# A change to a kernel

A Trainium2 kernel in raw Bass. Each change is traced through the code before it is run; then its result is given, and at the end why.

## The inputs

From the reference program:

~~~python
D_MODEL = 1024
BATCH = 1
SEQ = 512
DEPTH = 2
N_EVEN = (DEPTH + 1) // 2
N_ODD = DEPTH // 2
NSA_HEADS = 8
HEAD_DIM = 64
KV_GROUPS = 2
HEADS_PER_GROUP = NSA_HEADS // KV_GROUPS
N_BRANCH = 3
CMP_BLOCK = 32
CMP_STRIDE = 16
CMP_HIDDEN = 128
SEL_BLOCK = 64
SEL_TOPK = 8
WINDOW = 512
Q_BLOCK = 128
FORCE_BONUS = 1e4
NEG = -1e30
POOL_WIDTH = D_MODEL // 2
POOL_WINDOWS = (2, 4, 8, 16)
POOL_GROUPS = len(POOL_WINDOWS)
POOL_GROUP_DIM = POOL_WIDTH // POOL_GROUPS
NSA_WIDTH = NSA_HEADS * HEAD_DIM
KV_WIDTH = KV_GROUPS * HEAD_DIM
GATE_WIDTH = NSA_HEADS * N_BRANCH
IN_WIDTH = NSA_WIDTH + N_BRANCH * 2 * KV_WIDTH + GATE_WIDTH + POOL_WIDTH
MIX_WIDTH = NSA_WIDTH + POOL_WIDTH
CONV_WIDTH = 31
FFN_HIDDEN = -(-8 * D_MODEL // (3 * 256)) * 256
DEPTH_2 = 1
GLA_HEADS = 4
GLA_DK = 64
GLA_DV = 128
GLA_QK_DIM = GLA_HEADS * GLA_DK
GLA_V_DIM = GLA_HEADS * GLA_DV
GATE_RANK = 16
GATE_NORMALIZER = 16.0
CHUNK = 64
CONV_DIM = 512
CONV_WIDTH_2 = 3
IN_DIM = sum(IN_SPLITS)
def setup_inputs(seed=0):
    out = dict(first_inputs(seed))
    for name, value in second_inputs(seed + 1).items():
        if name != "x":
            out[name + "_2"] = value
    return out
def setup_inputs(seed=0):
    import zlib
    import numpy as np
    out = dict(_drawn_inputs(seed))
    spreads = {}
    factors = {'cmp_pos_k': 8.0,
     'conv_b_pw1': 3.768,
     'conv_ln_b': 4.489,
     'conv_b_pw2': 2.701,
     'b_gate_2': 3.8,
     'gn_g_2': 3.755,
     'ln3_g_2': 27.76}
    for name, (base, spread) in spreads.items():
        noise = np.random.default_rng([zlib.crc32(name.encode()), seed]).standard_normal(out[name].shape)
        drawn = base * np.exp(spread * noise) if base else spread * noise
        out[name] = __import__('jax').numpy.asarray(drawn.astype(out[name].dtype))
    for name, factor in factors.items():
        out[name] = (out[name] * factor).astype(out[name].dtype)
    return out
~~~

## The kernel

This version passes the check below. Parts that the changes do not touch are left out, as marked.

~~~python
from contextlib import ExitStack
import concourse.bass as bass
from concourse import mybir
F32 = mybir.dt.float32
F32R = mybir.dt.float32r
ALU = mybir.AluOpType
ACT = mybir.ActivationFunctionType
AXX = mybir.AxisListType.X
P = 128
S = 512
TB = S // P
D = 1024
KD = D // P
SLOT = 2048
NH, GR, HPG, DH = 8, 2, 4, 64
NCMP = 31
NCP = 32
FH = 2816
KF = FH // P
KHALF = KF // 2
# ... lines 21 to 27 stand in the diff
NCH = S // CH
GH, GDK, GDV = 4, 64, 128
LEVELS = (32, 16, 8, 4, 2, 1)
PHASES = [
    ("kvc", 1, 2), ("q", 2, 2), ("ck", 1, 1), ("ua", 1, 2), ("cv", 1, 1), ("gate", 1, 1), ("ub", 1, 2),
    ("kvs", 1, 2), ("kvw", 1, 2), ("pool", 1, 4), ("mix", 4, 2),
    ("up1", KF, 2), ("dn1", 16, 0.5), ("pw1", 8, 2), ("pw2", 4, 2), ("up2", KF, 2), ("dn2", 16, 0.5),
# ... lines 35 to 37 left out
N0, T0, F0 = {}, {}, {}
_n = _t = _f = 0
for _name, _c, _per in PHASES:
    N0[_name], T0[_name], F0[_name] = _n, _t, _f
# ... lines 42 to 47 left out
COL = {}
_c = 0
for _name, _k in PARAMS:
    COL[_name] = _c
    _c += _k
COL["conv_w_dw"] = P
# ... lines 54 to 59 stand in the diff
MIX, FFN1, CONVIN, LN, FFN2, FINAL, GLAIN, FFN3, PLE, OUT = range(10)
OFF = {3: 0, 2: 512, 0: 896, 1: 1024}
BOTH = P + CONV * KD
class Chain:
    def __init__(self, eng, sem):
        self.eng, self.sem, self.base, self.j = eng, sem, 0, 0
    def link(self, ins, behind=0):
        ins.then_inc(self.sem, 1)
        self.j += 1
        self.eng.wait_ge(self.sem, self.base + (self.j - behind))
    def loop(self, i, per, first=0):
        self.before = self.base + self.j
        self.base, self.j, self.per = i * per + (self.before - first * per), 0, per
    def done(self, count):
        assert self.j == self.per, self.j
        self.base, self.j = self.before + count * self.per, 0
def petaps(m):
    return PELAST if m == KD - 1 else PETAPS
def program(nc, t):
    ctx = ExitStack()
    with ctx:
        def sb(name, shape, dt=F32):
            return ctx.enter_context(nc.sbuf_tensor(name, shape, dt))
        sems = {}
        def sem(name):
            if name not in sems:
                sems[name] = ctx.enter_context(nc.semaphore(name))
            return sems[name]
# ... lines 88 to 97 left out
        ident = sb("ident", [P, P])
        par = sb("par", [P, 4 * P])
# ... lines 100 to 108 left out
        def region(parts):
            got = []
            with ExitStack() as r:
                for name, shape, dt in parts:
                    got.append(r.enter_context(nc.sbuf_tensor(name, shape, dt)))
            return got
        (q_hi, q_lo, k_hi, k_lo, vf, v_tm, cmp, g_tm, kbd, kbd_hi, kbd_lo, vbd, ghid, w2c, cvalid, pinv, up,
         wsum, dist, slopes, biast, s_sb, pt, acc, mx, nmx, sm, rec, rg, cmx, csm,
         ) = region([
# ... lines 118 to 139 left out
        gsig = t2[0:24, 0]
        cbias = s_sb[:, 1, 0:TB * 256].rearrange("p (b c) -> p b c", b=TB)
        c2 = acc[:, 0:2, :]
        cmpf = acc[:, 2:4, :].rearrange("p b c -> p (b c)")[:, 0:16 * 62].rearrange("p (k n) -> p k n", k=16)
        y_f = [t1[:, 0], t1[:, 1], t3[:, 0], t3[:, 1]]
# ... lines 145 to 155 stand in the diff
            ("q2", [P, 2, S], F32), ("k2", [P, 2, S], F32), ("v2f", [P, GH, S], F32),
            ("v2", [P, TB, GH * GDV], F32), ("gs", [P, GH, S], F32), ("cbt", [P, 4, S], F32),
            ("ccx", [P, 2, 2 + S], F32), ("at", [P, GH, S], F32), ("glr", [16, S], F32), ("wgu", [16, 256], F32),
            ("la", [P, 2 * S], F32), ("la2", [P, 2 * S], F32), ("scan1", [P, 2 * S], F32),
            ("bc", [P, 2 * S], F32), ("qkd", [P, 2, 2 * S], F32), ("glm", [P, len(LEVELS), CH], F32),
# ... lines 161 to 167 left out
        pf_hi, pf_lo = region([("pf_hi", [P, 2, S], F32R), ("pf_lo", [P, 2, S], F32R)])
        ps = [ctx.enter_context(nc.psum_tensor(f"ps{i}", [P, S], F32)) for i in range(8)]
# ... lines 170 to 172 left out
        panel_done, tile_done, bank_free = sem("panel_done"), sem("tile_done"), sem("bank_free")
# ... lines 174 to 177 left out
        def _(sp):
            def load(n, slot, halves):
                if not (isinstance(n, int) and n < 2):
                    sp.wait_ge(split_done, n - 1)
                for dst, src in halves:
                    sp.dma_start(dst, src).then_inc(raw_full[slot], 16)
            def slot8(s):
                return raw[:, s].rearrange("p (k j c) -> p k j c", k=KD, j=2)
            def cols256(w, c0, s):
                v = w.rearrange("(k p) n -> p k n", p=P)
                r = raw[:, s].rearrange("p (k c) -> p k c", k=KD)
                return [(r[:, 0:4, :], v[:, 0:4, c0]), (r[:, 4:8, :], v[:, 4:8, c0])]
            def pair(w, c0, c1, s):
                v = w.rearrange("(k p) n -> p k n", p=P)
                r = slot8(s)
                return [(r[:, :, 0, :], v[:, :, c0]), (r[:, :, 1, :], v[:, :, c1])]
# ... lines 194 to 197 left out
            def looped(name, count, halves):
                with sp.Fori(0, count // 2) as i:
                    for j in range(2):
                        n = N0[name] + j
                        load(2 * i + n, n % 2, halves(2 * i + j, n % 2))
            w = t["nsa_w_in"][0]
            first_w = cols256(w, bass.ds(512, 256), 0)
            sp.dma_start(par[:, 0:P], t["par"][:, 0:P]).then_inc(sem("gains_in"), 16)
            for half in range(2):
                sp.dma_start(*first_w[half]).then_inc(sem(f"w{half}_in"), 16)
                for c in (2 * half, 2 * half + 1):
                    sp.dma_start(x[:, 2 * c:2 * c + 2, :], t["x"][:, 2 * c:2 * c + 2, :]).then_inc(sem(f"x{c}_in"), 16)
            load(1, 1, cols256(w, bass.ds(0, 256), 1))
            sp.dma_start(par[:, P:], t["par"][:, P:]).then_inc(sem("par_in"), 16)
            sp.dma_start(ident[:, :], t["ident"]).then_inc(sem("ident_in"), 16)
            load(2, 0, cols256(w, bass.ds(256, 256), 0))
# ... lines 214 to 218 left out
            straight("ua", 1, lambda i, s: cols256(w, bass.ds(1304, 256), s))
# ... lines 220 to 223 left out
            straight("ub", 1, lambda i, s: cols256(w, bass.ds(1560, 256), s))
            for j, name in enumerate(("kvs", "kvw")):
                straight(name, 1, lambda i, s: cols256(w, bass.ds(768 + 256 * j, 256), s))
# ... lines 227 to 229 left out
            looped("mix", 4, lambda i, s: cols256(t["mix_w_out"][0], bass.ds(i * 256, 256), s))
            def ffn(up, dn, wg, wu, wd, off):
                looped(up, KF, lambda i, s: pair2(wg, bass.ds(i * 128, 128), wu, bass.ds(off + i * 128, 128), s))
# ... lines 233 to 235 left out
                with sp.Fori(0, KD) as m:
                    for h in range(2):
                        s = (n + h) % 2
                        load(2 * m + n + h, s, [
                            (r[s][:, 0:6, :], wdv[:, h, 0:6, bass.ds(m * P, P)]),
                            (r[s][:, 6:KHALF, :], wdv[:, h, 6:KHALF, bass.ds(m * P, P)])])
            def pair2(wa, c0, wb, c1, s):
                r = slot8(s)
                return [(r[:, :, 0, :], wa.rearrange("(k p) n -> p k n", p=P)[:, :, c0]),
# ... lines 245 to 252 stand in the diff
                (slot8(s)[:, a:a + 4, 0, 0:16], w2.rearrange("(k p) n -> p k n", p=P)[:, a:a + 4, 1536:1552])
                for a in (0, 4)])
            straight("qk2", 2, lambda i, s: cols256(w2, bass.ds(256 * i, 256), s))
            straight("v2", 2, lambda i, s: cols256(w2, bass.ds(512 + 256 * i, 256), s))
            straight("cb2", 2, lambda i, s: cols256(w2, bass.ds(1552 + 256 * i, 256), s))
            looped("ccx", 4, lambda i, s: pair(w2, bass.ds(i * 128 + 2064, 128), bass.ds(i * 128 + 2576, 128), s))
            straight("g2", 2, lambda i, s: cols256(w2, bass.ds(1024 + 256 * i, 256), s))
            looped("mix2", 4, lambda i, s: cols256(t["w_out_2"][0], bass.ds(i * 256, 256), s))
            ffn("up3", "dn3", t["w_gate_upffn_2"][0], t["w_gate_upffn_2"][0], t["w_down_2"][0], FH)
            def ple(i, s):
                r = raw[:, s, 0:1280].rearrange("p (k c) -> p k c", c=P)
                return [(r[:, 0:8], t["w_ple_gate_2"][0].rearrange("(k p) n -> p k n", p=P)[:, :, bass.ds(i * P, P)]),
                        (r[:, 8:10], t["w_ple_proj_2"][0].rearrange("(k p) n -> p k n", p=P)[:, :, bass.ds(i * P, P)])]
            looped("ple", 8, ple)
            for k in range(KD):
                sp.wait_ge(sem("y_ready"), k + 1)
                sp.dma_start(t["out"][:, k, :], x[:, k, :]).then_inc(sem("y_out"), 16)
            sp.wait_ge(sem("y_out"), 16 * KD)
        @block.gpsimd
        def _(pool):
# ... lines 273 to 277 left out
            for dst, src in ((w2c[:, 0], t["cmp_k_w2"][0]), (w2c[:, 1], t["cmp_v_w2"][0]), (cbias[:, :, :], t["cbias"]),
                             (cvalid[:, :, :], t["cvalid"]), (dist[:, :], t["dist"]), (slopes[:, :], t["slopes"]),
                             (pinv[:, :], t["pinv"])):
                pool.dma_start(dst, src).then_inc(sem("att_consts"), 16)
            pool.wait_ge(sem("att_consts"), 16 * 7)
            pool.wait_ge(sem("att_zero"), 1)
            own = Chain(pool, sem("pool_seq"))
            def biases_of(r):
                if r >= 2:
                    pool.wait_ge(sem("s_taken"), 3 * (2 * r - 2))
                for g in range(GR):
                    c = r + g * HPG
                    ins = pool.tensor_tensor(biases[r % 2][g], dist[:, :], slopes[:, c:c + 1].broadcast_to([P, S]),
# ... lines 291 to 294 left out
            for gi in range(4):
                pool.wait_ge(bank_free, T0["ua" if gi < 2 else "ub"] + gi % 2 + 5)
                src, lo, w = up[:, gi], 0, 2 << gi
                for lev in range(gi + 1):
                    step = 1 << lev
                    lo += step
                    dst = wsum[:, lev % 2]
                    own.link(pool.tensor_tensor(dst[:, lo:], src[:, lo:], src[:, lo - step:PPAD + S - step], ALU.add))
                    src = dst
                pool.tensor_scalar(src[:, PPAD + w:], src[:, PPAD + w:], 1.0 / w, None, ALU.mult)
                own.link(pool.tensor_tensor(src[:, PPAD:PPAD + w], src[:, PPAD:PPAD + w], pinv[:, 0:w], ALU.mult))
                pool.tensor_tensor(up[:, gi, PPAD:], src[:, PPAD:], up[:, gi, PPAD:], ALU.subtract)\
                    .then_inc(sem("d_ready"), 1)
# ... lines 308 to 316 stand in the diff
                    pool.wait_ge(sem("zc_ready"), m + 3)
                pool.wait_ge(sem("zsum_ready"), i + 1)
                pool.tensor_tensor(zsum[:, :].unsqueeze(1), zsum[:, :].unsqueeze(1), zc[:, m:m + 1, :], ALU.add)\
                    .then_inc(sem("zsum_ready"), 1)
                pool.wait_ge(sem("sq_ready"), 8 * LN + i + 1)
                pool.wait_ge(sem("sq_added"), 8 * LN + i)
                pool.tensor_tensor(sqacc[:, :], sqacc[:, :], sq[:, i % 2], ALU.add).then_inc(sem("sq_added"), 1)
            def diagonals(m):
                j = m % 2
                n = N0["pw1"] + m + 1
                pool.wait_ge(hi_done, n + 1)
                pool.wait_ge(split_done, n)
# ... lines 329 to 343 stand in the diff
                        .then_inc(sem("ln_pool"), 1)
                    pool.wait_ge(sem("ln_pool"), 1)
                    add_channels(KD - 3, 0)
                if m >= 2:
                    add_channels(m - 2 if m < KD - 1 else KD - 2, m - 1)
# ... lines 349 to 351 left out
            for k in range(OWN, KD):
                pool.tensor_tensor(zc[:, k:k + 1, :], zc[:, k:k + 1, :], mean[:, :].unsqueeze(1), ALU.subtract)\
# ... lines 354 to 362 left out
            def distance(lev):
# ... lines 364 to 369 left out
                ends = b3[:, :, last:last + 1].broadcast_to([P, 2 * S // (2 * m), 2 * m])
                pool.tensor_tensor(d3, *((b3, ends) if lev < len(LEVELS) else (ends, b3)), ALU.subtract)\
                    .then_inc(sem("dd_ready"), 1)
                pool.wait_ge(sem("dd_ready"), lev + 1)
            def short_conv(k):
                pool.wait_ge(sem("ccx_ready"), k + 1)
                for tap in range(3):
                    col = COL["conv_w_2"] + tap * 4 + k
                    own.link(pool.tensor_tensor(t3[:, min(tap, 1)], ccx[:, k % 2, tap:tap + S],
                                                par[:, col:col + 1].broadcast_to([P, S]), ALU.mult))
# ... lines 380 to 391 left out
            pool.wait_ge(panel_done, N0["dn3"] + 2)
            pool.dma_start(t3[:, :, :], t["p_2"]).then_inc(sem("p_in"), 16)
        @block.scalar
        def _(act):
            seq = Chain(act, sem("act_seq"))
            def hi(n, i=0, cols=SLOT):
                act.wait_ge(raw_full[n % 2], 32 * i + 32 * ((n + 1) // 2))
                if n >= 2:
                    act.wait_ge(panel_done, 2 * i + (n - 1))
                act.activation(whi[:, n % 2, 0:cols], raw[:, n % 2, 0:cols], ACT.Copy).then_inc(hi_done, 1)
            def square(q, k, src, kk=None):
                if q or k >= 2:
                    act.wait_ge(sem("sq_added"), k + (8 * q - 1))
                act.activation(sq[:, (k if kk is None else kk) % 2], src, ACT.Square).then_inc(sem("sq_ready"), 1)
            def cast(dst, src, name, scale=1.0):
                act.activation(dst, src, ACT.Copy, scale=scale).then_inc(sem(name), 1)
            def gain(q, k):
                return par[:, bass.ds(NORMS[q] + k, 1)]
            def root(q):
                act.wait_ge(sem("sumsq"), q + (0 if q > LN else 1))
                act.activation(rstd[:, :], ps[4][:, :], ACT.Sqrt, bias=(eps5 if q == LN else eps6)[:, :],
                               scale=1.0 / D).then_inc(sem("std_ready"), 1)
            def root_tokens(q):
                act.wait_ge(sem("sumsq"), q + (0 if q > LN else 1))
                act.activation(tok_rstd, ps[4][:, 0:TB], ACT.Sqrt, bias=(eps5 if q == LN else eps6)[:, :],
                               scale=1.0 / D).then_inc(sem("std_ready"), 1)
# ... lines 418 to 433 left out
            def compressed(j):
                act.wait_ge(sem("cmp_set"), j + 1)
                if j:
                    act.wait_ge(panel_done, N0["ck"] + 1)
# ... lines 438 to 487 left out
            act.wait_ge(panel_done, N0["kvw"] + 1)
# ... lines 489 to 507 left out
            def late(q, name, use, ahead=0):
                for i in range(4):
                    if i >= ahead:
                        hi(N0[name] + i + 1)
                    for k in (2 * i, 2 * i + 1):
# ... lines 513 to 517 left out
                        if k == KD - 1:
                            act.wait_ge(panel_done, N0[name] + 4)
                            cast(act_hi[:, k], x[:, k], f"xhi{q}", gain(q, k))
                        square(q, k, x[:, k])
            late(FFN1, "mix", 0)
            def ffn(f, q, up_, dn, qn):
                hi(N0[up_] + 1)
                root(q)
                def hidden(i, j, more):
# ... lines 527 to 529 left out
                    cast(hid_hi[:, bass.ds(2 * i + j, 1), :], t1[:, j], "hidden_hi")
# ... lines 531 to 537 left out
                with act.Fori(0, 2) as i:
                    for j in range(4):
# ... lines 540 to 542 left out
                        xk = x[:, bass.ds(4 * i + j, 1), :]
                        if qn == FINAL:
# ... lines 545 to 547 left out
                                               scale=gain(FINAL, 4 * i + j) if c else 1.0).then_inc(sem("sq_ready"), 1)
                            cast(act_hi[:, bass.ds(4 * i + j, 1), :], xk, f"xhi{GLAIN}",
                                 par[:, bass.ds(4 * i + (BOTH + j), 1)])
                        else:
                            square(qn, 4 * i + j, xk, j)
# ... lines 553 to 569 stand in the diff
                if m == KD - 1:
                    act.wait_ge(sem("ln_pe"), 1)
                    act.activation(mean[:, :], bank(T0["pw1"] + 12)[:, :], ACT.Copy).then_inc(sem("ln_act"), 1)
                    act.wait_ge(sem("ln_pool"), 1)
                    square(LN, KD - 3, zc[:, 0])
                if m >= 2:
                    act.wait_ge(sem("zc_ready"), m + 2)
                    square(LN, m - 2 if m < KD - 1 else KD - 2, zc[:, m - 1])
            hi(N0["pw2"] + 1)
            act.activation(spare, eps5[:, :], ACT.Sqrt)
            act.wait_ge(sem("zc_ready"), KD + 2)
            square(LN, KD - 1, zc[:, KD - 1])
            act.wait_ge(sem("ln_pe"), 2 + 1)
            act.activation(mean[:, :], ps[4][:, :], ACT.Copy).then_inc(sem("ln_act"), 1)
            act.wait_ge(sem("ln_dve"), 1 + 1)
            act.activation(tok_rstd, tok_rstd, ACT.Sqrt, bias=eps5[:, :]).then_inc(sem("std_ready"), 1)
            seq.link(act.activation(spare, eps5[:, :], ACT.Silu))
            for k in range(KD):
# ... lines 588 to 590 left out
                seq.link(act.activation(silu[k % 2][:, :], t1[:, k % 2], ACT.Silu,
                                        scale=par[:, COL["conv_ln_g"] + k:COL["conv_ln_g"] + k + 1],
                                        bias=par[:, COL["conv_ln_b"] + k:COL["conv_ln_b"] + k + 1]))
                cast(act_hi[:, k], silu[k % 2][:, :], "zhi")
            late(FFN2, "pw2", 1, 1)
# ... lines 596 to 598 left out
            act.activation(tok_first, ps[4][:, 0:TB], ACT.Sqrt, bias=eps6[:, :], scale=1.0 / D)\
                .then_inc(sem("std_ready"), 1)
            act.wait_ge(sem("second_sum"), 1)
            act.activation(tok_rstd, tok_sum, ACT.Sqrt, bias=eps6[:, :], scale=1.0 / D).then_inc(sem("std_ready"), 1)
# ... lines 603 to 652 left out
            act.wait_ge(panel_done, N0["ple"])
# ... lines 654 to 671 left out
        def _(pe):
            def mm3(out, lhs, rhs, start, stop):
                pe.matmul(out, lhs[0], rhs[0], start=start, stop=False)
                pe.matmul(out, lhs[0], rhs[1], start=False, stop=False)
                return pe.matmul(out, lhs[1], rhs[0], start=False, stop=stop)
# ... lines 677 to 681 left out
            def tile(T, i4, lhs, rhs, ks, sig, start=True, stop=True, act_wait=None, last=True):
                if start:
                    pe.wait_ge(bank_free, i4 + (T + 1))
                for k in ks:
                    if act_wait:
                        pe.wait_ge(*(act_wait(k) if callable(act_wait) else (sem(act_wait), k + 1)))
                    ins = mm3(bank(T)[:, :], lhs(k), rhs(k), start and k == ks[0], stop and k == ks[-1])
                if last:
                    ins.then_inc(sig, 1)
# ... lines 691 to 699 left out
            def first_panel(name, act_wait, mid=None):
# ... lines 701 to 703 left out
                for k in range(KD):
# ... lines 705 to 707 left out
                    for c in range(2):
                        ins = mm3(bank(T + c)[:, :], slot(n, k, 256, c * P), act_k(k), k == 0, k == KD - 1)
                        if k == KD - 1:
                            ins.then_inc(panel_done if c else tile_done, 1)
            def last_panel(name):
# ... lines 713 to 716 left out
                for k in range(KD):
                    mm3(bank(T + 1)[:, :], slot(n, k, 256, P), act_k(k), k == 0, k == KD - 1)\
                        .then_inc(sem("act_free") if k < KD - 1 else panel_done, 1)
# ... lines 720 to 727 left out
            def repeat_rstd(count, src=tok_rstd, dst=5):
                pe.wait_ge(sem("tok_inv"), count)
# ... lines 730 to 745 left out
            def compress(j, name):
# ... lines 747 to 754 left out
                ins.then_inc(panel_done, 1)
# ... lines 756 to 809 left out
            ins.then_inc(panel_done, 1)
# ... lines 811 to 841 left out
            def transposed(p, g):
                u = 2 * p + g
                pe.wait_ge(sem("p_ready"), u + 1)
                for kbs, bk, name, count in (((0,), 4, "pt_a", 2 * u - 1), ((1, 3), 5, "pt_v", u), ((2,), 6, "pt_a", 2 * u)):
                    if u:
                        pe.wait_ge(sem(name), count)
# ... lines 848 to 867 left out
            def pool_groups(gs):
                pe.wait_ge(split_done, n + 1)
                for gi in gs:
                    pe.wait_ge(sem("d_lo"), gi + 1)
                    mm3(ps[4 + gi][:, :], slot(n, gi, P), act_k(4 + gi), True, True)\
                        .then_inc(sem("pooled") if gi < 3 else panel_done, 1)
# ... lines 874 to 896 left out
            for k in range(4):
                for b in range(TB):
                    ins = pe.transpose(ps[4 + k][:, b * P:(b + 1) * P], acc[:, b, k * P:(k + 1) * P], ident[:, :])
# ... lines 900 to 905 left out
            def ffn(f, q, up_, dn):
# ... lines 907 to 912 left out
                with pe.Fori(0, 2) as i:
                    for j in range(4):
                        for h in range(2):
# ... lines 916 to 918 left out
                            tile(T + j, 4 * i, lambda k: slot(m, k, P),
                                 lambda k: (hid_hi[:, h * KHALF + k], hid_lo[:, h * KHALF + k]),
                                 range(KHALF), panel_done, start=h == 0, stop=h == 1)
            ffn(0, FFN1, "up1", "dn1")
            first_panel("pw1", f"act{CONVIN}", lambda: sumsq(CONVIN))
            panel2("pw1", 1)
# ... lines 925 to 939 stand in the diff
                panel2("pw1", m)
            pe.wait_ge(bank_free, T0["pw1"] + 14 + 4)
            pe.matmul(bank(T0["pw1"] + 12)[:, :], minus[:, :], z0_hi[:, :], start=True, stop=True)\
                .then_inc(sem("ln_pe"), 1)
            convolve(KD - 2)
            convolve(KD - 1)
            def add_tokens(out, src, start=False):
                for b in range(TB):
                    ins = pe.matmul(out[:, b:b + 1], src[:, b * P:(b + 1) * P], ones[:, 0:1],
                                    start=start and b == 0, stop=not start, skip_group_check=True)
                return ins
            offsets = bank(T0["pw1"] + 13)
            pe.wait_ge(sem("zsum_ready"), KD)
            add_tokens(offsets, zsum, True)
# ... lines 954 to 956 left out
            add_tokens(offsets, zc[:, KD - 1]).then_inc(sem("ln_pe"), 1)
# ... lines 958 to 960 left out
            for out in (ps[4], bank(T0["pw1"] + 12)):
                for b in range(TB):
                    ins = pe.matmul(out[:, b * P:(b + 1) * P], tok_first[:, b:b + 1].broadcast_to([P, P]), ident[:, :],
# ... lines 964 to 966 left out
            first_panel("pw2", "zlo")
            panel2("pw2", 1)
            panel2("pw2", 0, 1)
            last_panel("pw2")
# ... lines 971 to 973 left out
            tile(T0["glr"], 0, lambda k: slot(n, k), act_k, range(KD), panel_done, act_wait=f"act{GLAIN}")
# ... lines 975 to 1116 left out
        def _(ve):
# ... lines 1118 to 1123 left out
            def first(name, j, i=0):
                ve.wait_ge(tile_done, 2 * i + (F0[name] + j + 1))
                return bank(T0[name] + 2 * j)
            def second(name, j, i=0):
                ve.wait_ge(panel_done, 2 * i + (N0[name] + j + 1))
                return bank(T0[name] + 2 * j + 1)
            def scaled(dst, src, parts=slice(0, P)):
                ve.tensor_tensor(dst, src[parts, :], rstd[parts, :], ALU.mult).then_inc(bank_free, 1)
# ... lines 1132 to 1139 left out
            def low(dst, src, high, wait, count, sig, scale=None):
                ve.wait_ge(sem(wait), count)
                if scale is None:
                    ve.tensor_tensor(dst, src, high.bitcast(F32), ALU.subtract).then_inc(sem(sig), 1)
                else:
                    ve.scalar_tensor_tensor(out=dst, in0=src, scalar=scale, in1=high.bitcast(F32), op0=ALU.mult,
                                            op1=ALU.subtract).then_inc(sem(sig), 1)
# ... lines 1147 to 1152 left out
            def inv_tokens(q, count):
# ... lines 1154 to 1159 left out
                ve.wait_ge(sem("rstd_repeated"), count)
# ... lines 1161 to 1180 left out
            ve.wait_ge(sem("par_in"), 16)
# ... lines 1182 to 1188 left out
            def blocks(j):
                pos = par[:, COL["cmp_pos_v" if j else "cmp_pos_k"]:][:, 0:16]
                for g in range(GR):
                    for h in range(2):
                        src = c2[:, g, 16 * h:16 * h + 16 * NCMP].rearrange("p (n l b) -> p l n b", l=8, b=2)[:, :, :, 0]
# ... lines 1194 to 1199 left out
            def compressed_sum(j, name):
                out = bank(T0[name])
                ve.wait_ge(panel_done, N0[name] + 1)
# ... lines 1203 to 1212 left out
            for i in range(2):
                for c in range(2):
                    src = (second if c else first)("q", i)
# ... lines 1216 to 1250 left out
            ve.tensor_tensor(c3, c3, over(cmx[:, :]), ALU.subtract).then_inc(sem("cmp_dve"), 1)
            ve.wait_ge(panel_done, N0["gate"] + 1)
# ... lines 1253 to 1288 left out
            def copy_v(br, src):
                ve.wait_ge(sem("vT_ready"), br + 1)
                ve.tensor_copy(v_tm[:, br, :, :].rearrange("p k c -> p (k c)"), src[:, :]).then_inc(sem("v_copied"), 1)
# ... lines 1292 to 1344 left out
            def pooled(gi):
                ve.wait_ge(*((sem("pooled"), gi + 1) if gi < 3 else (panel_done, N0["pool"] + 1)))
# ... lines 1347 to 1380 left out
            def late(q, name, bias=None, ahead=0):
                for i in range(4):
                    if i >= ahead:
                        lo(N0[name] + i + 1)
                    for c in range(2):
                        k = 2 * i + c
                        src = (second if c else first)(name, i)
                        if bias is None:
                            ve.tensor_tensor(x[:, k], x[:, k], src[:, :], ALU.add).then_inc(bank_free, 1)
# ... lines 1390 to 1400 left out
            def ffn(f, q, up_, dn, qn):
# ... lines 1402 to 1420 left out
                if qn == FINAL:
                    ve.wait_ge(sem("hidden_lo"), KF * (f + 1))
                    ve.tensor_tensor(par[:, BOTH:BOTH + KD], par[:, NORMS[FINAL]:NORMS[FINAL] + KD],
                                     par[:, NORMS[GLAIN]:NORMS[GLAIN] + KD], ALU.mult)
                    seq.link(ve.memset(rstd[:, :], 0.0))
                with ve.Fori(0, 2) as i:
                    for j in range(4):
                        lo(N0[dn] + 2 * j + 1, 4 * i)
                        lo(N0[dn] + 2 * j + 2, 4 * i)
                        ve.wait_ge(panel_done, 8 * i + (N0[dn] + 2 * j + 2))
                        k = 4 * i + j
                        xk = x[:, bass.ds(k, 1), :]
                        ve.tensor_tensor(xk, xk, bank(T0[dn] + j)[:, :], ALU.add).then_inc(bank_free, 1)
                        kk = bass.ds(k, 1)
                        if qn == FINAL:
# ... lines 1436 to 1440 left out
                            low(act_lo[:, kk, :], xk, act_hi[:, kk, :], f"xhi{GLAIN}", k + 1, f"act{GLAIN}",
                                par[:, bass.ds(BOTH + k, 1)])
# ... lines 1443 to 1446 left out
            ve.tensor_scalar(minus[:, :], ones[:, :], -1.0 / P, None, ALU.mult)
            ve.memset(z[:, 0, 0:CPAD], 0.0).then_inc(sem("conv_done"), 2)
            ve.memset(z[:, 1, 0:CPAD], 0.0).then_inc(sem("zc_ready"), 2)
            inv(CONVIN)
            sums = (ps[4], ps[7])
            def gate_and_value(m):
                value, gate = first("pw1", m), bank(T0["pw1"] + 2 * m + 1)
                ve.tensor_tensor(value[:, :], value[:, :], rstd[:, :], ALU.mult).then_inc(sem("glu_value"), 1)
                ve.wait_ge(panel_done, N0["pw1"] + m + 1)
                ve.tensor_tensor(t2[:, m % 2], gate[:, :], rstd[:, :], ALU.mult).then_inc(sem("glu_gate"), 1)
            def glu(m):
# ... lines 1458 to 1463 stand in the diff
            def taps(m, which):
                j, start = m % 2, petaps(m)
                for tap in which:
                    zt, c, total = z[:, j, tap:tap + S], P + tap * KD + m, sums[(tap - start) % 2]
                    w = par[:, c:c + 1]
                    if tap == start:
                        b = COL["conv_b_dw"] + m
                        ve.tensor_scalar(total[:, :], zt, w, par[:, b:b + 1], ALU.mult, ALU.add).then_inc(bank_free, 2)
                        continue
                    if tap == start + 1:
                        ins = ve.tensor_scalar(total[:, :], zt, w, None, ALU.mult)
                    else:
                        if tap == start + 2:
                            ve.wait_ge(bank_free, T0["pw1"] + 2 * m + 6)
                        out = t1[:, j] if tap == CONV - 2 else total[:, :]
                        ins = ve.scalar_tensor_tensor(out=out, in0=zt, scalar=w, in1=total[:, :], op0=ALU.mult,
                                                      op1=ALU.add)
                    seq.link(ins, behind=int(tap < CONV - 1))
            def combine(m):
                ve.wait_ge(sem("conv_done"), m + 3)
                ve.tensor_tensor(zc[:, m], t1[:, m % 2], ps[5 + m % 2][:, :], ALU.add).then_inc(sem("zc_ready"), 1)
            middle, late_taps = CONV - 9, CONV - 4
            gate_and_value(0)
            for m in range(KD):
                glu(m)
                taps(m, range(petaps(m), middle))
                if m:
                    combine(m - 1)
                taps(m, range(middle, late_taps))
                if m < KD - 1:
                    gate_and_value(m + 1)
                taps(m, range(late_taps, CONV))
                last = sums[(CONV - 1 - petaps(m)) % 2]
                seq.link(ve.tensor_tensor(t1[:, m % 2], last[:, :], t1[:, m % 2], ALU.add))
# ... lines 1498 to 1500 left out
            ve.tensor_scalar(tok_first, offsets[:, 0:TB], 1.0 / D, None, ALU.mult).then_inc(sem("ln_dve"), 1)
# ... lines 1502 to 1504 left out
            ve.scalar_tensor_tensor(out=tok_rstd, in0=ps[5][:, 0:TB], scalar=1.0 / D, in1=tok_sum, op0=ALU.mult,
                                    op1=ALU.subtract).then_inc(sem("ln_dve"), 1)
# ... lines 1507 to 1514 left out
            for k in range(KD + 1):
                if k < KD:
# ... lines 1517 to 1520 left out
                    ve.tensor_tensor(t1[:, k % 2], zc[:, k], ps[7][:, :], ALU.mult).then_inc(sem("ln_scaled"), 1)
# ... lines 1522 to 1538 left out
            ve.wait_ge(panel_done, N0["glr"] + 1)
# ... lines 1540 to 1545 left out
            for i, dst in enumerate((q2, k2)):
# ... lines 1547 to 1555 left out
                for c in range(2):
                    src = (second if c else first)("qk2", i)
# ... lines 1558 to 1576 left out
            def add_level(lev):
                m = LEVELS[lev]
                for h in range(2):
# ... lines 1580 to 1584 left out
                    dst = at[:, 2 * h:2 * h + 2].rearrange("p a t -> p (a t)").rearrange(
# ... lines 1586 to 1589 left out
            def add_self(c):
                for half in range(2):
                    ve.wait_ge(sem("self_scores"), 2 * c + half + 1)
                    tmp, dst = t1[:, half, :], at[:, 2 * half + c]
# ... lines 1594 to 1596 left out
                    ve.tensor_tensor(dst, dst, tmp, ALU.add).then_inc(sem("self_added"), 1)
# ... lines 1598 to 1690 left out
            def ple(i, j, more):
                scaled(t1[:, j], first("ple", j, i))
                src = second("ple", j, i)
                ve.wait_ge(sem("ple_sig"), 2 * i + (j + 1))
                ve.tensor_tensor(t2[:, j], src[:, :], t3[:, j], ALU.mult).then_inc(bank_free, 1)
# ... lines 1696 to 1711 left out
_INS = ["x", "nsa_w_in", "cmp_k_w1", "cmp_k_w2", "cmp_v_w1", "cmp_v_w2", "pool_w", "mix_w_out", "conv_w_pw1",
        "conv_w_pw2", "ffn_w_gate", "ffn_w_up", "ffn_w_down", "p_2", "w_in_2", "w_gate_up_2", "w_out_2",
        "w_gate_upffn_2", "w_down_2", "w_ple_gate_2", "w_ple_proj_2"]
def constants():
    import numpy as np
    f = np.float32
    p, c = np.arange(P)[:, None], np.arange(S)[None, :]
    d = p - c + (S - P)
    slope = 2.0 ** (-8.0 * np.arange(1, NH + 1) / NH)
    tok = np.arange(P)[:, None, None] + P * np.arange(TB)[None, :, None]
    end = np.arange(NCP)[None, None, :] * 16 + 31
    cd = tok - end
    valid = (cd >= 0) & (np.arange(NCP)[None, None, :] < NCMP)
    cb = np.where(valid[:, :, None, :], -slope[None, None, :, None] * cd[:, :, None, :], -1e30)
    glm = np.zeros((P, len(LEVELS), CH), f)
    for lev, m in enumerate(LEVELS):
        t = np.arange(CH)
        blk = t // m
        glm[:, lev] = (np.arange(P)[:, None] // m == 2 * blk[None, :])
    return {
        "ident": np.eye(P, dtype=f),
        "dist": np.where(d >= 0, d, 1e30).astype(f),
        "slopes": np.broadcast_to(-slope, (P, NH)).astype(f),
        "cbias": cb.reshape(P, TB, 256).astype(f),
        "cvalid": valid.astype(f),
        "pinv": np.broadcast_to(1.0 / np.arange(1, PPAD + 1), (P, PPAD)).astype(f),
        "glm": glm,
    }
def columns(inputs):
    import numpy as np
    rows = np.zeros((4 * P, P), np.float32)
    def put(first, a):
        a = np.asarray(a).reshape(-1, P)
        rows[first:first + len(a)] = a
    for name, count in PARAMS:
# ... lines 1747 to 1752 stand in the diff
        return a.reshape(S, -1, P).transpose(2, 1, 0)
    if name == "nsa_w_in":
        a = a.copy()
        a[0, :, 0:NH * DH] = a[0, :, 0:NH * DH].reshape(D, GR, HPG, DH).transpose(0, 2, 1, 3).reshape(D, NH * DH)
    return a
def kernel(**inputs):
# ... lines 1759 to 1763 left out
    consts = {**constants(), "par": columns(inputs)}
    for name in _INS + _CONSTS:
        a = _np.ascontiguousarray(consts[name] if name in consts else laid_out(name, inputs[name]))
        arrays[f"in_{name}_dram"] = a
        tensors[name] = nc.dram_tensor(f"in_{name}_dram", a.shape, mybir.dt.from_np(a.dtype), kind="ExternalInput").ap()
# ... lines 1769 to 1771 left out
    return _np.ascontiguousarray(r.results[0]["out_0_dram"].transpose(2, 1, 0).reshape(1, S, D))
~~~

## The check

Each version is built for the chip and then run in the instruction-level simulator with its race detector on. The run must end, and the outputs must be finite and agree with the reference within bounds. A version can fail by a data race, a semaphore race, a deadlock, NaN or inf, wrong values, a read of memory that it has not written, or a refusal by the build. The simulator fills memory that was never written with NaN and refuses most reads of bytes that still belong to an earlier tile. The race detector takes semaphore waits and drains, with what follows from them, as order. Queue order serves between TensorE's matmuls and transposes, except in the row-tile case below; on another engine it does not order a compute instruction's write after an earlier compute instruction's read, whatever the distance. It also counts as data races, when nothing orders them, two engines on one PSUM bank and 32-partition quadrant, reads included; two matmuls from different row tiles of one tiling mode into one bank and quadrant; and two Pool instructions in which different Q7 cores both read or both write the same 16 partitions, the cores being counted from each operand's start partition. A wait on an engine's compute instruction covers its earlier compute instructions. Most reads of SBUF or PSUM bytes last written under another tensor's name are refused, padding included.

## Change 1, to the kernel above

~~~diff
--- before.py
+++ after.py
@@ -21,7 +21,9 @@
 IN1 = 1816
 CONV = 31
 CPAD = CONV - 1
-PETAPS, PELAST = 12, 15
+PETAPS, PELAST = 16, 20
+STRIP = 32
+NS = P // STRIP
 OWN = 3
 PPAD = 16
 CH = 64
@@ -54,6 +56,9 @@
 COL["conv_w_2"] = 3 * P
 COL["cmp_pos_k"] = 3 * P + 32
 COL["cmp_pos_v"] = 3 * P + 64
+COL["strip_taps"] = P
+COL["strip_last"] = 3 * P + 80
+COL["strip_eye"] = 3 * P + 84
 NORMS = [COL["mix_norm"], COL["ffn_norm"], COL["mix_norm"] + 8, COL["ffn_norm"] + 8, COL["final_norm"],
          COL["ln1_g_2"], COL["ln2_g_2"], COL["ln3_g_2"], COL["lnf_g_2"]]
 NORMS.insert(3, None)
@@ -145,11 +150,9 @@
         q_f, k_f = up[:, :, PPAD:], t2
         kvc = pc_t = pt[:, 0:2 * S].rearrange("p (j t) -> p j t", j=2)
         hid_hi, hid_lo = region([("hid_hi", [P, KF, S], F32R), ("hid_lo", [P, KF, S], F32R)])
-        z, zc, mean, zsum, z_hi, z_lo, tap_hi, tap_lo, diag_hi, diag_lo, z0_hi, minus = region([
+        z, zc, mean, zsum, z4, diag, z0_hi, minus = region([
             ("z", [P, 2, CPAD + S], F32), ("zc", [P, KD, S], F32), ("mean", [P, S], F32), ("zsum", [P, S], F32),
-            ("z_hi", [P, 2, CPAD + S], F32R), ("z_lo", [P, 2, CPAD + S], F32R),
-            ("tap_hi", [P, CONV * KD], F32R), ("tap_lo", [P, CONV * KD], F32R),
-            ("diag_hi", [P, 2, PELAST, P], F32R), ("diag_lo", [P, 2, PELAST, P], F32R),
+            ("z4", [P, 2, NS, S + PELAST - NS], F32), ("diag", [P, 2, NS * (PELAST // NS), STRIP], F32),
             ("z0_hi", [P, S], F32R), ("minus", [P, P], F32R),
         ])
         (q2, k2, v2f, v2, gs, cbt, ccx, at, glr, wgu, la, la2, scan1, bc, qkd, glm, kdt, qe) = region([
@@ -245,8 +248,24 @@
                         (r[:, :, 1, :], wb.rearrange("(k p) n -> p k n", p=P)[:, :, c1])]
             ffn("up1", "dn1", t["ffn_w_gate"][0], t["ffn_w_up"][0], t["ffn_w_down"][0], 0)
             w = t["conv_w_pw1"][0]
-            looped("pw1", 8, lambda i, s: pair(w, bass.ds(i * 128, 128), bass.ds(i * 128 + D, 128), s))
-            looped("pw2", 4, lambda i, s: cols256(t["conv_w_pw2"][0], bass.ds(i * 256, 256), s))
+            def stack(m):
+                b, width = m % 2, S + petaps(m) - NS
+                sp.wait_ge(sem("z_ready"), m + 1)
+                sp.wait_ge(sem("conv_done"), m + 1)
+                for i in range(NS):
+                    for j in range(NS):
+                        sp.dma_start(z4[j * STRIP:(j + 1) * STRIP, b, i, 0:width],
+                                     z[i * STRIP:(i + 1) * STRIP, b, j:j + width]).then_inc(sem(f"z_stacked{b}"), 16)
+            for m in range(KD):
+                n = N0["pw1"] + m
+                load(n, n % 2, pair(w, bass.ds(m * 128, 128), bass.ds(m * 128 + D, 128), n % 2))
+                if m >= 2:
+                    stack(m - 2)
+            for i in range(4):
+                n = N0["pw2"] + i
+                load(n, n % 2, cols256(t["conv_w_pw2"][0], bass.ds(i * 256, 256), n % 2))
+                if i < 2:
+                    stack(KD - 2 + i)
             ffn("up2", "dn2", t["ffn_w_gate"][1], t["ffn_w_up"][1], t["ffn_w_down"][1], 0)
             w2 = t["w_in_2"][0]
             straight("glr", 1, lambda i, s: [
@@ -308,9 +327,8 @@
                 pool.wait_ge(sem("d_ready"), gi + 1)
             for r in range(1, HPG):
                 biases_of(r)
-            pool.wait_ge(sem("tap_hi"), 1)
-            own.link(pool.tensor_tensor(tap_lo[:, :], par[:, P:P + CONV * KD], tap_hi[:, :].bitcast(F32),
-                                        ALU.subtract))
+            pool.wait_ge(panel_done, N0["pw1"])
+            pool.wait_ge(sem("par_in"), 16)
             pool.memset(zsum[:, :], 0.0).then_inc(sem("zsum_ready"), 1)
             def add_channels(i, m):
                 if m:
@@ -329,15 +347,14 @@
                 pool.tensor_tensor(wlo[:, n % 2], raw[:, n % 2], whi[:, n % 2].bitcast(F32), ALU.subtract)\
                     .then_inc(split_done, 1)
                 pool.wait_ge(sem("conv_done"), m + 1)
-                for src, dst in ((tap_hi, diag_hi), (tap_lo, diag_lo)):
-                    count = petaps(m)
-                    w = src[:, :].bitcast(F32).rearrange("p (t m) -> p t m", m=KD)[:, 0:count, m:m + 1]
-                    ins = pool.tensor_tensor(dst[:, j, 0:count], ident[:, :].unsqueeze(1).broadcast_to([P, count, P]),
-                                             w.broadcast_to([P, count, P]), ALU.mult)
+                eye = par[:, COL["strip_eye"]:COL["strip_eye"] + STRIP].unsqueeze(1)
+                parts = [(0, NS * PETAPS // NS, COL["strip_taps"] + m * PETAPS)]
+                if m == KD - 1:
+                    parts.append((PETAPS, PELAST - PETAPS, COL["strip_last"]))
+                for first, count, c in parts:
+                    ins = pool.tensor_tensor(diag[:, j, first:first + count], eye.broadcast_to([P, count, STRIP]),
+                                             par[:, c:c + count].unsqueeze(2).broadcast_to([P, count, STRIP]), ALU.mult)
                 ins.then_inc(sem("diag_ready"), 1)
-                pool.wait_ge(sem("z_hi"), m + 1)
-                pool.tensor_tensor(z_lo[:, j], z[:, j], z_hi[:, j].bitcast(F32), ALU.subtract)\
-                    .then_inc(sem("z_lo"), 1)
                 if m == KD - 1:
                     pool.wait_ge(sem("ln_act"), 1 + 1)
                     pool.tensor_tensor(zc[:, 0:1, :], zc[:, 0:1, :], mean[:, :].unsqueeze(1), ALU.add)\
@@ -553,17 +570,12 @@
                             cast(act_hi[:, bass.ds(4 * i + j, 1), :], xk, f"xhi{qn}", gain(qn, 4 * i + j))
             ffn(0, FFN1, "up1", "dn1", CONVIN)
             root(CONVIN)
-            act.wait_ge(panel_done, N0["pw1"])
-            cast(tap_hi[:, :], par[:, P:P + CONV * KD], "tap_hi")
             for m in range(KD):
                 hi(N0["pw1"] + m + 1)
                 b = COL["conv_b_pw1"] + 8 + m
                 act.wait_ge(sem("glu_gate"), m + 1)
                 act.activation(t3[:, m % 2], t2[:, m % 2], ACT.Sigmoid, bias=par[:, b:b + 1])\
                     .then_inc(sem("glu_sig"), 1)
-                act.wait_ge(sem("z_ready"), m + 1)
-                act.wait_ge(sem("conv_done"), m + 1)
-                cast(z_hi[:, m % 2], z[:, m % 2], "z_hi")
                 if m == 1:
                     act.wait_ge(sem("zc_ready"), 3)
                     cast(z0_hi[:, :], zc[:, 0], "ln_act")
@@ -925,15 +937,16 @@
             def convolve(m):
                 j = m % 2
                 pe.wait_ge(sem("diag_ready"), m + 1)
-                pe.wait_ge(sem("z_lo"), m + 1)
+                pe.wait_ge(sem(f"z_stacked{j}"), 16 * NS * NS * (m // 2 + 1))
                 pe.wait_ge(sem("zc_ready"), m + 1)
                 if m:
                     pe.wait_ge(sem("ln_act"), 1)
                     pe.matmul(ps[5 + j][:, :], minus[:, :], z0_hi[:, :], start=True, stop=False)
-                for tap in range(petaps(m)):
-                    ins = mm3(ps[5 + j][:, :], (diag_hi[:, j, tap, :], diag_lo[:, j, tap, :]),
-                              (z_hi[:, j, tap:tap + S], z_lo[:, j, tap:tap + S]), m == 0 and tap == 0,
-                              tap == petaps(m) - 1)
+                groups = petaps(m) // NS
+                for q in range(groups):
+                    for i in range(NS):
+                        ins = pe.matmul(ps[5 + j][i * STRIP:(i + 1) * STRIP, :], diag[:, j, q * NS + i, :],
+                                        z4[:, j, i, q * NS:q * NS + S], start=m == 0 and q == 0, stop=q == groups - 1)
                 ins.then_inc(sem("conv_done"), 1)
             for m in range(2, KD):
                 convolve(m - 2)
@@ -1458,6 +1471,8 @@
                 value, b = bank(T0["pw1"] + 2 * m), COL["conv_b_pw1"] + m
                 ve.wait_ge(sem("glu_value"), m + 1)
                 ve.wait_ge(sem("glu_sig"), m + 1)
+                if m >= 2:
+                    ve.wait_ge(sem(f"z_stacked{m % 2}"), 16 * NS * NS * (m // 2))
                 ve.scalar_tensor_tensor(out=z[:, m % 2, CPAD:], in0=value[:, :], scalar=par[:, b:b + 1],
                                         in1=t3[:, m % 2], op0=ALU.add, op1=ALU.mult).then_inc(sem("z_ready"), 1)
                 ve.wait_ge(sem("z_ready"), m + 1)
@@ -1747,6 +1762,12 @@
         put(COL[name], inputs[name])
     for name in ("conv_w_dw", "conv_w_2", "cmp_pos_k", "cmp_pos_v"):
         put(COL[name], inputs[name])
+    taps = np.zeros((32, D), np.float32)
+    taps[0:CONV] = inputs["conv_w_dw"][0]
+    taps = taps.reshape(8, NS, KD, NS, STRIP).transpose(2, 0, 3, 1, 4).reshape(KD, 8 * NS, P)
+    put(COL["strip_taps"], taps[:, 0:PETAPS])
+    put(COL["strip_last"], taps[KD - 1, PETAPS:PELAST])
+    put(COL["strip_eye"], np.tile(np.eye(STRIP, dtype=np.float32), (1, NS)))
     return rows.T
 def laid_out(name, a):
     if name in ("x", "p_2"):
~~~

### Trace

1. Hunks in order.
 - Constants: PETAPS 16, PELAST 20, STRIP 32, NS 4.
 - COL: strip_taps at 128, strip_last at 464, strip_eye at 468.
 - Region: z_hi, z_lo, tap_hi, tap_lo, diag_hi and diag_lo go; z4 [P,2,4,528] F32 and diag [P,2,20,32] F32 come.
 - SP: pw1 and pw2 loads unrolled; `stack(m)` issues 16 SBUF-to-SBUF DMAs on z_stacked0/1.
 - Pool: tap_lo goes, waits on panel_done and par_in come; diag is built from par; z_lo goes.
 - ACT: the tap_hi and z_hi casts go, with their waits.
 - PE: `convolve` uses 32-column fp32 matmuls into ps[5+j].
 - DVE: `glu` gains a z_stacked wait.
 - Host: the three par blocks are filled.

2. Do the par columns collide? strip_taps holds 8*16=128 rows, 128..255. These overwrite conv_w_dw rows tap*8+m for taps 0..15. DVE reads `P + tap * KD + m` from tap 16, column 256 up, so no tap it needs is lost. cmp_pos_v spans 448..463 (`[:, 0:16]`), strip_last 464..467, strip_eye 468..499, all below 512. BOTH is 376..383. The put of conv_w_dw comes first, so the overwrite goes the intended way.

3. Is the tap arithmetic right? `reshape(8, NS, KD, NS, STRIP).transpose(2, 0, 3, 1, 4)` gives row q*4+i of block m, with partition j*32+c holding tap 4q+j of channel m*128+i*32+c. Eye column r is 1 where p%32==r. diag[p,q*4+i,c] is therefore that tap on a 32-wide diagonal. z4[j*32+c,i,u] = z[i*32+c, j+u]; with u=4q+t the product sums z at 4q+j+t, matching DVE's `zt = z[:, j, tap:tap+S]`. Strip i lands in partitions 32i..32i+31. The last trip, m=7, has q=4 from diag[16:20], filled by the second part from strip_last. The sum is right for all 16 or 20 taps.

4. Bounds: width = 512+16-4 = 524 for m<7; the largest read is 12+512 = 524. For m=7 width is 528, the largest read is 16+512 = 528, and the source ends at 3+528 = 531 of 542. No unwritten column is read, under the z4 name or diag name.

5. Operand legality. The matmul has K=128 fp32 rows, M=32, N=512, output at partitions 0/32/64/96: the Trainium skill's tensor page allows column tiles at these starts. All strips use the full row span, so no two row tiles meet in one bank. Stationary and moving are both F32. Pool's multiplies read and write SBUF only. The DMAs take partitions through dim 0 alone, with equal [32,width] shapes.

6. Accumulation flags. For m=0 each strip starts at q=0; would the next strip's start clear the last one's bits? The PSUM page of the Trainium skill makes the zero region bank × written quadrants, so strip 1 leaves quadrant 0 alone. For m≥1 the `minus` matmul starts all four quadrants and the strips add with start False. Sound by that rule; the skill does not describe the simulator's own view of groups.

7. z4 reuse. stack(2) needs conv_done 3. The pad memset gives 2, convolve(0) the third, and convolve(0) itself waited for z_stacked0 ≥ 256. So stack(2)'s writes follow PE's reads, and no increment of it can feed the earlier wait. convolve(6) waits 256*4=1024, exactly four stacks on sem 0. Each threshold requires all 16 DMAs' full increments.

8. z reuse. glu(2) overwrites z[:,0], which stack(0) reads: `ve.wait_ge(sem(f"z_stacked{m % 2}"), 16 * NS * NS * (m // 2))` gives 256. DVE's own taps are linked by seq. The left pads are memset before the glu that raises z_ready, and SP's wait on that instruction covers them.

9. Region aliasing. All regions share a base; hid_hi/hid_lo cover 90112 bytes. The new one sums to 4336+16384+2048+2048+16896+5120+2048+512 = 49392. Who orders zsum and diag after dn1's reads, with the tap_hi wait gone? `pool.wait_ge(panel_done, N0["pw1"])` does. z4 follows z_ready. For ACT's z0_hi, `hi(N0["pw1"] + 1)` waits panel_done at the same N0["pw1"]. Before hid is rewritten in up2, conv_done → combine → zc_ready carries order past z4's readers.

10. Removed ACT waits on z_ready and conv_done. Does sigmoid(2) overwrite t3[:,0] while glu(0) reads it? ACT waits glu_gate ≥ 3, raised in gate_and_value(2), which DVE issues after glu(1); a wait on it covers glu(0). The cast of zc[:,0] keeps its zc_ready wait. That suspicion ends there.

11. Removed Pool wait on z_hi. Pool no longer touches z. diag[:,j] is rewritten after conv_done m+1, i.e. convolve(m-2). add_channels keeps zc_ready and sq_ready. wlo's write still follows hi_done, whose ACT instruction waited panel_done. For m=7 two multiplies write disjoint diag rows from partition 0, so each core stays on its own partitions, and the increment is on the second.

12. Could SP deadlock, now that stack(m-2) sits before load(m+1)? Trip m=2: load(panel 2) needs panel 0's split; stack(0) needs glu(0), hence panel 0 and sigmoid(0), neither needing panel 3. Middle, m=5: stack(3) needs z_ready 4 and convolve(1); convolve(1) needs stack(1), already issued, and diagonals(1), which needs panel 2. PE's convolve(3) precedes panel 5, and load(5) precedes stack(3). End: pw2 panel 0 loads after stack(5); diagonals(6) needs panel 7, loaded before stack(5). stack(6) needs glu(6) and convolve(4). pw2 panel 1 needs panel 7's split from diagonals(6), and stack(7) needs convolve(5). No cycle.

13. DVE parities. start=16: tap 29 uses sums[1] and writes t1, tap 30 uses sums[0], and last = sums[(30-16)%2] = sums[0]. For m=7, (30-20)%2 = 0 too. With middle=22, the m=7 ranges are 20..21, 22..26, 27..30, and start+2=22 still waits bank_free. Later writers of ps[4] in lines 954–966 are partly left out; the ln_dve increments come after this DVE work.

14. Weighing: no fault found. The riskiest new access is the DMA write of z4 under PE's reads, closed by `sp.wait_ge(sem("conv_done"), m + 1)`. Remaining doubt lies in the strip matmuls inside a group opened over 128 partitions and in left-out lines. The forecast is a pass.

Verdict before the run: it passes the check (chance of passing: 82 in 100).

### Result

The version passed the check.

## Why change 1 passed

A near version failed with a semaphore race:

~~~text
SemaphoreRace: SP (I-223) increments semaphore 118:z_stacked from 256 to 272 and is not ordered after PE (I-4511)'s wait for it >= 256, which can be met by SP (I-202) (incremented it to 16), SP (I-203) (incremented it to 32), SP (I-204) (incremented it to 48), SP (I-205) (incremented it to 64), SP (I-206) (incremented it to 80), SP (I-207) (incremented it to 96), SP (I-208) (incremented it to 112), SP (I-209) (incremented it to 128), SP (I-210) (incremented it to 144), SP (I-211) (incremented it to 160), SP (I-212) (incremented it to 176), SP (I-213) (incremented it to 192), SP (I-214) (incremented it to 208), SP (I-215) (incremented it to 224), SP (I-216) (incremented it to 240), SP (I-217) [cut]
~~~

From that version to this one:

~~~diff
--- before.py
+++ after.py
@@ -256,5 +256,5 @@
                     for j in range(NS):
                         sp.dma_start(z4[j * STRIP:(j + 1) * STRIP, b, i, 0:width],
-                                     z[i * STRIP:(i + 1) * STRIP, b, j:j + width]).then_inc(sem("z_stacked"), 16)
+                                     z[i * STRIP:(i + 1) * STRIP, b, j:j + width]).then_inc(sem(f"z_stacked{b}"), 16)
             for m in range(KD):
                 n = N0["pw1"] + m
@@ -938,5 +938,5 @@
                 j = m % 2
                 pe.wait_ge(sem("diag_ready"), m + 1)
-                pe.wait_ge(sem("z_stacked"), 16 * NS * NS * (m + 1))
+                pe.wait_ge(sem(f"z_stacked{j}"), 16 * NS * NS * (m // 2 + 1))
                 pe.wait_ge(sem("zc_ready"), m + 1)
                 if m:
@@ -1473,5 +1473,5 @@
                 ve.wait_ge(sem("glu_sig"), m + 1)
                 if m >= 2:
-                    ve.wait_ge(sem("z_stacked"), 16 * NS * NS * (m - 1))
+                    ve.wait_ge(sem(f"z_stacked{m % 2}"), 16 * NS * NS * (m // 2))
                 ve.scalar_tensor_tensor(out=z[:, m % 2, CPAD:], in0=value[:, :], scalar=par[:, b:b + 1],
                                         in1=t3[:, m % 2], op0=ALU.add, op1=ALU.mult).then_inc(sem("z_ready"), 1)
~~~

The easiest place to break is counting sixteen DMAs per `stack(m)` while the next stack can already be in flight. `stack(1)` waits for `z_ready` 2 and `conv_done` 2. The pad memset alone supplies that 2, so nothing makes `stack(1)` follow `convolve(0)`'s wait.

The near version used one `z_stacked` for both parities. PE I-4511 waits for 256, likely `convolve(0)`. I-223, likely the first DMA of `stack(1)`, raises 256 to 272 unordered with that wait. The Trainium skill's DMA page gives the danger: when DMAs in flight share a semaphore, a later one's increments can fill an earlier wait's count, so unlanded bytes are read. The message names the missing order after that wait; order after the increments that the wait counted would also have served.

Here `sem(f"z_stacked{b}")` moves `stack(1)` to another semaphore. The next increments of `z_stacked0` come from `stack(2)`, behind `sp.wait_ge(sem("conv_done"), m + 1)`, which is 3: the pads' 2 plus `convolve(0)`, which waited for 256 first. `glu(2)`'s wait on 256 is covered too, because `stack(2)` waits for `z_ready` 3, raised by that glu. Within one stack sharing is sound: 16 DMAs times 16 is 256, so the wait needs every increment. The simulator pass does not settle the chip; no chip run is shown.

The trace in hindsight. Step 7 decided it: `stack(2)` needs `conv_done` 3, so its increments follow `convolve(0)`'s wait, and each threshold is the full total, 256 up to 1024. Step 8 gave the `glu(2)` wait of 256 but did not test whether `stack(2)` could feed it; `z_ready` 3 closes that.

Step 6 left the simulator's view of strip matmuls open, and the pass settles that for the simulator only. Step 13 rested partly on the left-out lines around `ps[4]`; the pass shows no race there.

To carry over. When double-buffered DMAs signal a reader, check for each wait whether the next buffer's increments on that same semaphore are ordered after it or after the increments that it counts; one semaphore per buffer, with the refill behind the reader's completion, satisfied this here.
